# A change to a kernel

A Trainium2 kernel in raw Bass for eight cores. Each change is traced through the code before it is run; then its result is given, and at the end why.

## The inputs

From the reference program:

~~~python
D_MODEL = 1024
BATCH = 8
SEQ = 4096
DEPTH = 1
D_RNN = 1024
RNN_BLOCKS = 16
RNN_BLOCK_W = D_RNN // RNN_BLOCKS
CONV_W = 4
LRU_C = 8.0
N_Q_HEADS = 16
N_KV_HEADS = 4
GROUP = N_Q_HEADS // N_KV_HEADS
HEAD_DIM = 64
D_ATTN = N_Q_HEADS * HEAD_DIM
D_KV = N_KV_HEADS * HEAD_DIM
WINDOW = 128
BLOCK = 128
ALIBI_MAX_BIAS = 8.0
N_BRANCH = 2
EPS = 1e-6
SPLIT_SIZES = (D_RNN, D_RNN, D_ATTN, D_KV, D_KV, D_ATTN, N_BRANCH * D_MODEL)
D_IN = sum(SPLIT_SIZES)
SPLIT_POINTS = tuple(int(v) for v in np.cumsum(SPLIT_SIZES)[:-1])
def setup_inputs(seed: int = 0) -> dict:
    key = jax.random.key(seed)
    ks = jax.random.split(key, 16)
    f32 = jnp.float32
    x = jax.random.normal(ks[0], (BATCH, SEQ, D_MODEL), f32)
    pre_norm_g = 1.0 + 0.05 * jax.random.normal(ks[1], (DEPTH, D_MODEL), f32)
    w_in = jax.random.normal(ks[2], (DEPTH, D_MODEL, D_IN), f32) * D_MODEL ** -0.5
    b_gate = 0.01 * jax.random.normal(ks[3], (DEPTH, N_BRANCH * D_MODEL), f32)
    conv_w = jax.random.normal(ks[4], (DEPTH, CONV_W, D_RNN), f32) * CONV_W ** -0.5
    conv_b = 0.01 * jax.random.normal(ks[5], (DEPTH, D_RNN), f32)
    w_rg_a = jax.random.normal(ks[6], (DEPTH, RNN_BLOCKS, RNN_BLOCK_W, RNN_BLOCK_W), f32) * RNN_BLOCK_W ** -0.5
    b_rg_a = 0.01 * jax.random.normal(ks[7], (DEPTH, RNN_BLOCKS, RNN_BLOCK_W), f32)
    w_rg_x = jax.random.normal(ks[8], (DEPTH, RNN_BLOCKS, RNN_BLOCK_W, RNN_BLOCK_W), f32) * RNN_BLOCK_W ** -0.5
    b_rg_x = 0.01 * jax.random.normal(ks[9], (DEPTH, RNN_BLOCKS, RNN_BLOCK_W), f32)
    a0 = jax.random.uniform(ks[10], (DEPTH, D_RNN), f32, minval=0.9, maxval=0.999)
    a_base = a0 ** (1.0 / LRU_C)
    lru_lambda = jnp.log(a_base) - jnp.log1p(-a_base)
    attn_sinks = 0.5 * jax.random.normal(ks[11], (DEPTH, N_Q_HEADS), f32)
    w_rnn_out = jax.random.normal(ks[12], (DEPTH, D_RNN, D_MODEL), f32) * D_RNN ** -0.5
    w_attn_out = jax.random.normal(ks[13], (DEPTH, D_ATTN, D_MODEL), f32) * D_ATTN ** -0.5
    w_out = jax.random.normal(ks[14], (DEPTH, D_MODEL, D_MODEL), f32) * D_MODEL ** -0.5
    post_norm_g = 1.0 + 0.05 * jax.random.normal(ks[15], (DEPTH, D_MODEL), f32)
    return {"x": x, "pre_norm_g": pre_norm_g, "w_in": w_in, "b_gate": b_gate,
            "conv_w": conv_w, "conv_b": conv_b, "w_rg_a": w_rg_a, "b_rg_a": b_rg_a,
            "w_rg_x": w_rg_x, "b_rg_x": b_rg_x, "lru_lambda": lru_lambda,
            "attn_sinks": attn_sinks, "w_rnn_out": w_rnn_out, "w_attn_out": w_attn_out,
            "w_out": w_out, "post_norm_g": post_norm_g}
~~~

## The kernel

This version passes the check below. Parts that the changes do not touch are left out, as marked.

~~~python
import numpy as np
from contextlib import ExitStack
import concourse.bass as bass
import concourse.mybir as mybir
from concourse.bass_utils import run_bass_kernel_spmd
F32 = mybir.dt.float32
BF16 = mybir.dt.bfloat16
AF = mybir.ActivationFunctionType
ALU = mybir.AluOpType
D = 1024
T = 4096
TC = 512
# ... lines 13 to 24 left out
PV_QS = 80
PV_SINK = 88
PV_N = 104
SLOPES = [2.0 ** (-8.0 * (i + 1) / 16.0) for i in range(16)]
DC_HBA, DC_HBX, DC_HBG, DC_S, DC_HS, DC_NSINK = 0, 8, 16, 32, 40, 48
# ... lines 30 to 39 stand in the diff
def cast_of(piece):
    for i, (p0, p1) in enumerate(CASTS):
        if p0 <= piece < p1:
# ... lines 43 to 45 left out
def steps(nch):
    for tt in range(4):
        yield "Fs", 0, tt
    for tt in range(4):
        yield "Ft", 0, tt
    for n in range(nch + 1):
        rec, mer = n < nch, n > 0
        for i in range(8):
            if rec:
                yield "RX", n, i
# ... lines 56 to 83 left out
        fills = {
# ... lines 85 to 87 left out
            4: [[*nxt("Fs", 0)], [("AG", n, 4)], [("AG", n, 5)]],
            5: [[("AG", n, 6)], [("AG", n, 7)], [*out(2), *nxt("Fs", 1)]],
            6: [[*out(3)], [*nxt("Ft", 0), *nxt("Fs", 2)], [*nxt("Ft", 1), *nxt("Fs", 3)]],
            7: [[*out(4)], [*nxt("Ft", 2)], [*nxt("Ft", 3)]],
# ... lines 92 to 94 left out
        yield "K", n, 0
        yield "Q", n, 0
        yield "Q", n, 1
        yield "K", n, 1
        yield "GA", n, 7
        yield "S", n, 0
        yield "Q", n, 2
        yield "Q", n, 3
        yield "RS", n, 3
# ... lines 104 to 113 stand in the diff
            f = fills[u]
            if u < 8:
                yield "S", n, 2 * u
            yield "T", n, 2 * u - 2
            yield "T", n, 2 * u - 1
            yield from f[0]
# ... lines 120 to 131 stand in the diff
        yield "VP", n, 0
def ring_tiles(ph, ch, i):
    if ph == "GA":
        return [("ga", ch, i), ("gx", ch, i)]
    if ph == "ML":
# ... lines 137 to 163 stand in the diff
        return nc.dram_tensor(name, shape, F32, kind="ExternalInput").ap()
    x = inp("x", [T, D])
# ... lines 166 to 171 left out
    out = nc.dram_tensor("out", [T, D], F32, kind="ExternalOutput").ap()
    scr = nc.dram_tensor("scr", [NP, 128, 8, 256], BF16, kind="Internal").ap()
    sb = nc.alloc_sbuf_tensor
# ... lines 175 to 180 left out
    pv = sb("pv", [128, PV_N], F32)
    dc = sb("dc", [128, 64], F32)
    ident = sb("ident", [128, 128], BF16)
    identf = sb("identf", [128, 128], F32)
# ... lines 185 to 191 stand in the diff
    ygr = [sb("ygr%d" % i, [128, 8, TC], BF16) for i in range(2)]
    yga = sb("yga", [128, 8, TC], BF16)
    mrg = sb("mrg", [128, 8, TC], BF16)
    qT = sb("qT", [128, 8, TC], BF16)
# ... lines 196 to 205 stand in the diff
    cstate = sb("cstate", [128, 8, 4], F32)
    hstate = sb("hstate", [128, 8], F32)
    ssf = sb("ssf", [128, 4], F32)
    rstf = sb("rstf", [128, 4], F32)
# ... lines 210 to 222 stand in the diff
        return PTM[:, n % 2].rearrange("p a b -> p (a b)").bitcast(F32)[:, k * 512:(k + 1) * 512]
    def A(n):
        return AW[:, n % 4, :]
    def W(n):
        return AW[:, 4 + n % 4, :]
    order = list(steps(nch))
    ring = {}
    for ph, ch, i in order:
        for key in ring_tiles(ph, ch, i):
            t = len(ring)
# ... lines 233 to 246 stand in the diff
        S = {name: es.enter_context(nc.semaphore("s_" + name)) for name in SEMS}
        block = es.enter_context(nc.Block())
        def freed(key):
            return S["bank%d" % ring[key][1]]
        def wait_room(e, key):
            t, b, k = ring[key]
            if k:
                e.wait_ge(S["bank%d" % b], k)
        def wait_tile(e, key):
            e.wait_ge(S["tiles"], ring[key][0] + 1)
        def wait_read(e, key):
            t, b, k = ring[key]
            e.wait_ge(S["bank%d" % b], k + 1)
        @block.sync
        def _(e):
            e.dma_start(out=pv[:], in_=pvec).then_inc(S["ld_pv"], 16)
            issued = 0
            def load_x(ch, tt):
                N = ch * 4 + tt
                if N >= 2:
                    e.wait_ge(S["h"], N - 1)
# ... lines 268 to 279 stand in the diff
                            e.wait_ge(S["tiles"], last_tile[issued - NRING] + 1)
                        s = issued % NRING
                        e.dma_start(out=wring[s][:], in_=scr[uses[issued]]).then_inc(S["ws%d" % s], 16)
# ... lines 283 to 290 left out
                elif ph == "S" and i == 4 and ch + 1 < nch:
                    load_x(ch + 1, 0)
                    load_x(ch + 1, 1)
# ... lines 294 to 313 stand in the diff
                wait_room(e, key)
                for d in range(8):
# ... lines 316 to 322 stand in the diff
                        wait_read(e, ("Ft", ch, tt))
                project(("RX", ch, i), weights("RX", ch, i), i % 2, hT[ch % 2])
            def RG(ch, i):
                project(("RG", ch, i), weights("RG", ch, i), i % 2, hT[ch % 2])
            def K(ch, i):
                project(("K", ch, i), weights("K", ch, i), i, hT[ch % 2])
            def Q(ch, i):
                project(("Q", ch, i), weights("Q", ch, i), i % 2, hT[ch % 2])
            def V(ch, i):
                ws = weights("V", ch, i)
                wait_room(e, ("V", ch, i))
                for k in range(2):
                    t0 = (2 * i + k) * 128
                    for d in range(8):
                        ins = e.matmul(bank(("V", ch, i))[:, k * 256:(k + 1) * 256], lhsT=hT[ch % 2][:, d, t0:t0 + 128],
                                       rhs=ws[:, d, :], start=(d == 0), stop=(d == 7))
                ins.then_inc(S["tiles"], 1)
            def GA(ch, c):
# ... lines 341 to 346 left out
                e.matmul(bank(("ga", ch, c))[:], lhsT=wga[:, c, :], rhs=cvb[n % 2][:], start=True, stop=True).then_inc(S["tiles"], 1)
                wait_room(e, ("gx", ch, c))
                e.matmul(bank(("gx", ch, c))[:], lhsT=wgx[:, c, :], rhs=cvb[n % 2][:], start=True, stop=True).then_inc(S["tiles"], 1)
            def Sc(ch, k):
                u, h = k // 2, k % 2
                p, b = u // 4, u % 4
                H = ch * 16 + k
                wait_read(e, ("Q", ch, 4 * p + 2 * h))
                wait_read(e, ("Q", ch, 4 * p + 2 * h + 1))
                wait_read(e, ("K", ch, p))
                for r in range(2):
                    if H:
                        e.wait_ge(S["stt"], 4 * (H - 1) + 2 * r + 2)
                    pr = slice(r * 64, (r + 1) * 64)
                    for jj in range(2):
                        ins = e.matmul(SB[r][:, jj * 256:(jj + 1) * 256], lhsT=qT[pr, 4 * p + 2 * h + jj, b * 128:(b + 1) * 128],
                                       rhs=kbuf[p][pr, b * 128:b * 128 + 256], start=True, stop=True)
# ... lines 364 to 370 stand in the diff
                    for kb in range(2):
                        c0 = ((i // 2 * 2 + kb) * 2 + i % 2) * 128
                        ins = e.transpose(bb[:, c0:c0 + 128], P(H)[:, i, kb * 128:(kb + 1) * 128], ident[:])
                ins.then_inc(S["tiles"], 1)
            def PV(ch, u):
                p, b = u // 4, u % 4
                if u == 0:
                    wait_read(e, ("V", ch, 0))
                    wait_read(e, ("V", ch, 1))
                wait_read(e, ("T", ch, 2 * u))
                wait_read(e, ("T", ch, 2 * u + 1))
# ... lines 382 to 390 stand in the diff
                project(("ml", ch, 2 * m), ws, 0, hT[ch % 2])
                project(("ml", ch, 2 * m + 1), ws, 1, hT[ch % 2])
            def MO(ch, m):
                ws = weights("MO", ch, m)
                if m == 0:
                    e.wait_ge(S["ygr"], ch * 8 + 8)
# ... lines 397 to 403 stand in the diff
                if ch == 0 and k == 0:
                    e.wait_ge(S["ld_wo"], 16)
                if k == 0:
                    e.wait_ge(S["mrg"], ch * 8 + 8)
                wait_room(e, ("O", ch, k))
                for m in range(8):
                    ins = e.matmul(bank(("O", ch, k))[:], lhsT=mrg[:, m, tt * 128:(tt + 1) * 128], rhs=wo[:, m, hf * 512:(hf + 1) * 512],
                                   start=(m == 0), stop=(m == 7))
                ins.then_inc(S["tiles"], 1)
            def Ft(ch, tt):
                N = ch * 4 + tt
                e.wait_ge(S["h"], N + 1)
                if N == 0:
                    e.wait_ge(S["ident"], 1)
                wait_room(e, ("Ft", ch, tt))
                bb = bank(("Ft", ch, tt))[:].bitcast(BF16)
                for d in range(8):
                    ins = e.transpose(bb[:, d * 128:(d + 1) * 128], hb[N % 2][:, d * 128:(d + 1) * 128], ident[:])
                ins.then_inc(S["tiles"], 1)
            e.wait_ge(S["setup_v"], 1)
            for ph, ch, i in order:
                if ph == "RX":
                    RX(ch, i)
                elif ph == "RG":
                    RG(ch, i)
                elif ph == "GA":
                    GA(ch, i)
                elif ph == "K":
                    K(ch, i)
                elif ph == "Q":
                    Q(ch, i)
                elif ph == "V":
                    V(ch, i)
                elif ph == "AG":
                    AG(ch, i)
                elif ph == "S":
                    Sc(ch, i)
                elif ph == "T":
# ... lines 442 to 447 stand in the diff
                    MO(ch, i)
                elif ph == "O":
                    O(ch, i)
                elif ph == "Ft":
                    Ft(ch, i)
        @block.scalar
        def _(e):
            e.wait_ge(S["ld_pv"], 16)
            e.activation(out=dc[:, DC_S:DC_S + 8], in_=pv[:, PV_LAM:PV_LAM + 8], func=AF.Exp, scale=-1.0).then_inc(S["setup_a"], 1)
            e.wait_ge(S["setup_a"], 1)
            e.activation(out=dc[:, DC_S:DC_S + 8], in_=dc[:, DC_S:DC_S + 8], func=AF.Ln, bias=1.0, scale=1.0).then_inc(S["setup_a"], 1)
            for ph, ch, i in order:
                if ph == "Fs":
                    N = ch * 4 + i
                    e.wait_ge(S["xt%d" % (N % 2)], 16 * (N // 2 + 1))
                    if N >= 2:
                        wait_tile(e, ("Ft", (N - 2) // 4, (N - 2) % 4))
# ... lines 465 to 467 left out
                elif ph == "Ft":
                    wait_tile(e, ("Ft", ch, i))
                    if ch >= 2 and i == 0:
                        wait_tile(e, ("ml", ch - 2, 15))
                    e.activation(out=hT[ch % 2][:, :, i * 128:(i + 1) * 128],
                                 in_=bank(("Ft", ch, i))[:].bitcast(BF16).rearrange("p (d t) -> p d t", d=8),
                                 func=AF.Identity).then_inc(freed(("Ft", ch, i)), 1)
                elif ph == "RX":
                    n = ch * 8 + i
                    wait_tile(e, ("RX", ch, i))
# ... lines 478 to 480 left out
                    e.activation(out=xr[n % 2][:, 3:3 + TC], in_=bank(("RX", ch, i))[:], func=AF.Identity).then_inc(freed(("RX", ch, i)), 1)
                elif ph == "CB":
# ... lines 483 to 486 left out
                    e.activation(out=cvb[n % 2][:], in_=cacc[n % 2][:], func=AF.Identity).then_inc(S["cvb"], 1)
                elif ph == "GA":
                    n = ch * 8 + i
                    if n == 0:
                        e.wait_ge(S["setup_v"], 2)
                    if n >= 4:
# ... lines 493 to 500 stand in the diff
                    wait_tile(e, ("gx", ch, i))
                    e.activation(out=W(n), in_=bank(("gx", ch, i))[:], func=AF.Tanh, scale=0.5,
                                 bias=dc[:, DC_HBX + i:DC_HBX + i + 1]).then_inc(freed(("gx", ch, i)), 1)
                    wait_read(e, ("ga", ch, i))
                    e.activation(out=A(n), in_=A(n), func=AF.Exp, scale=dc[:, DC_HS + i:DC_HS + i + 1],
                                 bias=dc[:, DC_HS + i:DC_HS + i + 1]).then_inc(S["a"], 1)
# ... lines 507 to 520 stand in the diff
                        e.wait_ge(S["kprev"], 2 * ch - 1 + i)
                    e.activation(out=kbuf[i][:, 128:128 + TC], in_=bank(("K", ch, i))[:], func=AF.Identity).then_inc(freed(("K", ch, i)), 1)
                elif ph == "Q":
                    wait_tile(e, ("Q", ch, i))
                    if ch:
                        e.wait_ge(S["s_full"], 32 * ch - (16 if i < 4 else 0))
                    e.activation(out=qT[:, i, :], in_=bank(("Q", ch, i))[:], func=AF.Identity,
                                 scale=pv[:, PV_QS + i:PV_QS + i + 1]).then_inc(freed(("Q", ch, i)), 1)
                elif ph == "V":
                    wait_tile(e, ("V", ch, i))
                    if ch:
                        e.wait_ge(S["vprev"], ch)
                    e.activation(out=vbuf[:, 1 + 2 * i:3 + 2 * i, :], in_=bank(("V", ch, i))[:].rearrange("p (t d) -> p t d", t=2),
                                 func=AF.Identity).then_inc(freed(("V", ch, i)), 1)
                elif ph == "AG":
                    wait_tile(e, ("AG", ch, i))
                    e.wait_ge(S["ygr"], ch * 8 + 8)
                    e.wait_ge(S["hst"], ch * 8 + 8)
                    e.activation(out=AW[:, i, :], in_=bank(("AG", ch, i))[:], func=AF.Tanh, scale=0.5).then_inc(S["agt"], 1)
                elif ph == "S":
                    H = ch * 16 + i
# ... lines 542 to 554 stand in the diff
                    if U >= 2:
                        wait_tile(e, ("PV", (U - 2) // 8, (U - 2) % 8))
                    if ch:
                        e.wait_ge(S["mrg"], ch * 8)
# ... lines 559 to 564 stand in the diff
                        e.wait_ge(S["mrg"], n - 1)
                    if i < 2:
                        wait_tile(e, ("PV", ch, 7))
                    for k in range(2):
                        wait_tile(e, ("ml", ch, 2 * i + k))
                        e.activation(out=M(n, k), in_=bank(("ml", ch, 2 * i + k))[:], func=AF.Tanh, scale=0.5,
                                     bias=dc[:, DC_HBG + k * 8 + i:DC_HBG + k * 8 + i + 1]).then_inc(freed(("ml", ch, 2 * i + k)), 1)
                elif ph == "O":
                    N, hf = ch * 4 + i // 2, i % 2
                    k = 2 * N + hf
                    wait_tile(e, ("O", ch, i))
# ... lines 576 to 579 left out
                    e.activation(out=junk[:], in_=bank(("O", ch, i))[:], func=AF.Square,
                                 accum_out=sso[:, N % 2 * 2 + hf:N % 2 * 2 + hf + 1]).then_inc(S["osq"], 1)
        @block.vector
        def _(e):
# ... lines 584 to 587 left out
            e.memset(vbuf[:, 0, :], 0.0)
            e.memset(cstate[:], 0.0)
            e.memset(hstate[:], 0.0).then_inc(S["setup_v"], 1)
            e.wait_ge(S["identf"], 2)
            e.tensor_copy(out=ident[:], in_=identf[:]).then_inc(S["ident"], 1)
# ... lines 593 to 601 stand in the diff
                            op0=ALU.mult).then_inc(S["setup_v"], 1)
            for ph, ch, i in order:
                if ph == "Fs":
                    N = ch * 4 + i
# ... lines 606 to 608 left out
                    e.scalar_tensor_tensor(out=hb[N % 2][:], in0=xt[N % 2][:], scalar=rstf[:, N % 4:N % 4 + 1], in1=gpre[:],
                                           op0=ALU.mult, op1=ALU.mult).then_inc(S["h"], 1)
                elif ph == "CV":
                    n = ch * 8 + i
                    wait_read(e, ("RX", ch, i))
                    e.wait_ge(S["xrh"], n + 1)
                    e.wait_ge(S["cv0"], n + 1)
                    for k in (2, 1, 0):
                        ins = e.scalar_tensor_tensor(out=cacc[n % 2][:], in0=xr[n % 2][:, k:k + TC],
                                                     scalar=pv[:, PV_CW + i * 4 + k:PV_CW + i * 4 + k + 1],
                                                     in1=cacc[n % 2][:], op0=ALU.mult, op1=ALU.add)
                        if k == 2:
                            ins.then_inc(S["cva"], 1)
                            e.wait_ge(S["cva"], n + 1)
                        elif k == 1:
                            ins.then_inc(S["cvb_"], 1)
                            e.wait_ge(S["cvb_"], n + 1)
                        else:
                            ins.then_inc(S["cv"], 1)
                elif ph == "GA":
# ... lines 629 to 631 left out
                    e.scalar_tensor_tensor(out=W(n), in0=W(n), scalar=1.0, in1=cacc[n % 2][:], op0=ALU.add,
                                           op1=ALU.mult).then_inc(S["w"], 1)
# ... lines 634 to 640 stand in the diff
                    e.wait_ge(S["u"], n + 1)
                    if ch:
                        e.wait_ge(S["hst"], n - 7)
                    e.tensor_tensor_scan(out=W(n), data0=A(n), data1=W(n), initial=hstate[:, i:i + 1],
                                         op0=ALU.mult, op1=ALU.add).then_inc(S["y"], 1)
                    e.wait_ge(S["y"], n + 1)
                    e.tensor_copy(out=hstate[:, i:i + 1], in_=W(n)[:, TC - 1:TC]).then_inc(S["hst"], 1)
# ... lines 648 to 654 stand in the diff
                    e.wait_ge(S["agt"], k + 1)
                    e.scalar_tensor_tensor(out=AW[:, i, :], in0=AW[:, i, :], scalar=1.0, in1=bank(("AG", ch, i))[:], op0=ALU.add,
                                           op1=ALU.mult).then_inc(freed(("AG", ch, i)), 1)
                elif ph == "S":
                    H = ch * 16 + i
                    u, h, s = i // 2, i % 2, H % 2
                    p = u // 4
# ... lines 662 to 668 stand in the diff
                        e.wait_ge(S["s_full"], 2 * H + k // 2 + 1)
# ... lines 670 to 705 stand in the diff
                        wait_tile(e, ("mo", ch, 2 * i + k))
                        wait_read(e, ("ml", ch, 2 * i + k))
                        e.scalar_tensor_tensor(out=M(n, k), in0=M(n, k), scalar=1.0, in1=bank(("mo", ch, 2 * i + k))[:], op0=ALU.add,
                                               op1=ALU.mult).then_inc(freed(("mo", ch, 2 * i + k)), 1)
                elif ph == "O":
# ... lines 711 to 715 left out
                    e.wait_ge(S["osq"], 2 * N + hf + 1)
                    e.tensor_tensor(out=ot[N % 2][:, hf * 512:(hf + 1) * 512], in0=bank(("O", ch, i))[:],
# ... lines 718 to 727 stand in the diff
            e.wait_ge(S["identf"], 1)
            e.affine_select(out=identf[:], in_=identf[:], pattern=[[-1, 128]], compare_op=ALU.not_equal, fill=1.0, base=0,
# ... lines 730 to 736 left out
            e.wait_ge(S["setup_v"], 1)
            e.wait_ge(S["ld_pv"], 16)
            for ph, ch, i in order:
                if ph == "Fs":
                    N = ch * 4 + i
# ... lines 742 to 749 left out
                elif ph == "RX":
# ... lines 751 to 756 left out
                    wait_read(e, ("RX", ch, i))
                    e.wait_ge(S["xrh"], n + 1)
                    e.tensor_copy(out=cstate[:, i, 0:3], in_=xr[n % 2][:, TC:TC + 3]).then_inc(S["cst"], 1)
                elif ph == "CV":
# ... lines 761 to 764 left out
                    e.tensor_scalar(out=cacc[n % 2][:], in0=xr[n % 2][:, 3:3 + TC], scalar1=pv[:, PV_CW + i * 4 + 3:PV_CW + i * 4 + 4],
                                    scalar2=pv[:, PV_CB + i:PV_CB + i + 1], op0=ALU.mult, op1=ALU.add).then_inc(S["cv0"], 1)
                elif ph == "GA":
                    n = ch * 8 + i
                    e.wait_ge(S["a"], n + 1)
                    if n >= 4:
# ... lines 771 to 782 stand in the diff
                    e.tensor_copy(out=kbuf[i][:, 0:128], in_=kbuf[i][:, TC:TC + 128]).then_inc(S["kprev"], 1)
                elif ph == "VP":
                    wait_tile(e, ("PV", ch, 7))
                    wait_read(e, ("V", ch, 1))
                    e.tensor_copy(out=vbuf[:, 0, :], in_=vbuf[:, 4, :]).then_inc(S["vprev"], 1)
                elif ph == "MO":
                    n = ch * 8 + i
                    wait_read(e, ("mo", ch, 2 * i))
                    wait_read(e, ("mo", ch, 2 * i + 1))
                    if ch and i == 0:
                        wait_tile(e, ("O", ch - 1, 7))
                    e.tensor_tensor(out=mrg[:, i, :], in0=M(n, 0), in1=M(n, 1), op=ALU.add).then_inc(S["mrg"], 1)
                elif ph == "O" and i % 2:
                    N = ch * 4 + i // 2
                    s = sso[:, 4 + N % 4:5 + N % 4]
# ... lines 798 to 801 left out
                    e.tensor_tensor(out=s, in0=sso[:, k:k + 1], in1=sso[:, k + 1:k + 2], op=ALU.add).then_inc(S["ssr"], 1)
                    e.wait_ge(S["ssr"], N + 1)
                    e.tensor_scalar(out=s, in0=s, scalar1=1.0 / D, scalar2=4.0 * EPS, op0=ALU.mult, op1=ALU.add).then_inc(S["ssr1"], 1)
# ... lines 805 to 808 left out
def _layouts(pre_norm_g, w_in, b_gate, conv_w, conv_b, w_rg_a, b_rg_a, w_rg_x, b_rg_x,
             lru_lambda, attn_sinks, w_rnn_out, w_attn_out, w_out, post_norm_g):
    f = np.float32
    W = np.ascontiguousarray(w_in[0], dtype=f)
    Wd = W.reshape(8, 128, 6656)
    o_rx, o_rg, o_q, o_k, o_v, o_ag, o_ml = 0, 1024, 2048, 3072, 3328, 3584, 4608
    def cols(c0, n):
        return Wd[:, :, c0:c0 + n].transpose(1, 0, 2)
# ... lines 817 to 833 stand in the diff
    wO = np.ascontiguousarray(w_out[0].reshape(8, 128, 1024).transpose(1, 0, 2), dtype=f)
    wG = np.zeros((2, 128, 8, 128), f)
# ... lines 836 to 839 left out
    pvec = np.zeros((128, PV_N), f)
    pvec[:, PV_CW:PV_CW + 32] = conv_w[0].reshape(4, 8, 128).transpose(2, 1, 0).reshape(128, 32)
    pvec[:, PV_CB:PV_CB + 8] = conv_b[0].reshape(8, 128).T
    pvec[:, PV_BA:PV_BA + 8] = b_rg_a[0].reshape(8, 128).T
    pvec[:, PV_BX:PV_BX + 8] = b_rg_x[0].reshape(8, 128).T
    pvec[:, PV_LAM:PV_LAM + 8] = lru_lambda[0].reshape(8, 128).T
    pvec[:, PV_BG:PV_BG + 16] = b_gate[0].reshape(16, 128).T
# ... lines 847 to 877 left out
~~~

## The check

Each version is built for the chip and then run in the instruction-level simulator with its race detector on. The run must end, and the outputs must be finite and agree with the reference within bounds. A version can fail by a data race, a semaphore race, a deadlock, NaN or inf, wrong values, a read of memory that it has not written, or a refusal by the build. The simulator fills memory that was never written with NaN and refuses most reads of bytes that still belong to an earlier tile.

## Change 1, to the kernel above

~~~diff
--- before.py
+++ after.py
@@ -30,10 +30,10 @@
 P_RX, P_RG, P_K, P_V, P_Q, P_AG, P_ML, P_MO = 0, 4, 8, 9, 10, 14, 18, 26
 SEMS = """setup_v setup_a identf ident tiles bank0 bank1 bank2 bank3 bank4 bank5
  ld_pv ld_gpre ld_gpost ld_dmask ld_wga ld_wgx ld_wo
- ws0 ws1 ws2 ws3 ws4 ws5 xt0 xt1 xres0 xres1 xres2 st0 st1 st2
+ ws0 ws1 ws2 ws3 ws4 ws5 xt0 xt1 xres0 xres1 st0 st1
  ssf rs1 rstf h
  xrh cst cv0 cva cvb_ cv cvb a e2 w hm u y hst tg ygr
- agt s_full stt ex rc nrm snk kprev vprev
+ agt s_full stt ex rc snk yg kprev vprev
  mrg osq ssr ssr1 ssr2 ob""".split() + ["cast%d" % i for i in range(15)]
 CASTS = [(0, 1), (4, 5), (1, 2), (5, 6), (2, 3), (6, 7), (3, 4), (7, 8), (8, 10), (10, 12), (12, 14), (14, 18), (18, 22), (22, 26),
          (26, 34)]
@@ -104,10 +104,8 @@
         yield "S", n, 1
         yield "RG", n, 6
         yield "V", n, 0
-        yield "N", n, 0
         yield "RY", n, 6
         yield "V", n, 1
-        yield "N", n, 1
         yield "RG", n, 7
         yield "RY", n, 7
         for u in range(1, 9):
@@ -120,12 +118,9 @@
             if u < 8:
                 yield "S", n, 2 * u + 1
             yield from f[1]
-            if u < 8:
-                yield "N", n, 2 * u
             yield "PV", n, u - 1
             yield from f[2]
-            if u < 8:
-                yield "N", n, 2 * u + 1
+            yield "YT", n, u - 1
             if u == 4:
                 yield "KP", n, 0
         yield "KP", n, 1
@@ -137,27 +132,27 @@
         return [("ml", ch, 2 * i), ("ml", ch, 2 * i + 1)]
     if ph == "MO":
         return [("mo", ch, 2 * i), ("mo", ch, 2 * i + 1)]
-    if ph in ("RX", "RG", "K", "Q", "V", "AG", "T", "PV", "O", "Ft"):
+    if ph in ("RX", "RG", "K", "Q", "V", "AG", "T", "PV", "YT", "O", "Ft"):
         return [(ph, ch, i)]
     return []
 def pieces_of(ph, i):
     if ph == "RX":
-        return P_RX + i // 2
+        return [P_RX + i // 2]
     if ph == "RG":
-        return P_RG + i // 2
+        return [P_RG + i // 2]
     if ph == "K":
-        return P_K
+        return [P_K]
     if ph == "V":
-        return P_V
+        return [P_V]
     if ph == "Q":
-        return P_Q + i // 2
+        return [P_Q + i // 2]
     if ph == "AG":
-        return P_AG + i // 2
+        return [P_AG + i // 4 * 2, P_AG + i // 4 * 2 + 1]
     if ph == "ML":
-        return P_ML + i
+        return [P_ML + i]
     if ph == "MO":
-        return P_MO + i
-    return None
+        return [P_MO + i]
+    return []
 def build_program(nch=NCH):
     nc = bass.Bass("TRN2", target_bir_lowering=False)
     def inp(name, shape):
@@ -185,7 +180,7 @@
     wring = [sb("wring%d" % i, [128, 8, 256], BF16) for i in range(NRING)]
     xt = [sb("xt%d" % i, [128, 1024], F32) for i in range(2)]
     hb = [sb("hb%d" % i, [128, 1024], BF16) for i in range(2)]
-    xres = [sb("xres%d" % i, [128, 1024], F32) for i in range(3)]
+    xres = [sb("xres%d" % i, [128, 1024], F32) for i in range(2)]
     ot = [sb("ot%d" % i, [128, 1024], F32) for i in range(2)]
     junk = sb("junk", [128, 512], BF16)
     hT = [sb("hT%d" % i, [128, 8, TC], BF16) for i in range(2)]
@@ -196,10 +191,12 @@
     kbuf = [sb("kbuf%d" % p, [128, 128 + TC], BF16) for p in range(2)]
     vbuf = sb("vbuf", [128, 5, 256], BF16)
     SC = [sb("SC%d" % i, [128, 4, 257], F32) for i in range(2)]
-    PE_ = sb("probs", [128, 4, 4, 256], BF16)
+    probs = sb("probs", [128, 4, 4, 258], BF16)
+    yo = [sb("yo%d" % i, [128, 512], F32) for i in range(2)]
+    yg = [sb("yg%d" % i, [128, 512], BF16) for i in range(2)]
     PTM = sb("PTM", [128, 2, 4, 512], BF16)
     AW = sb("AW", [128, 8, TC], F32)
-    TG = [sb("TG%d" % i, [128, TC], F32) for i in range(3)]
+    TG = [sb("TG%d" % i, [128, TC], F32) for i in range(2)]
     xr = [sb("xr%d" % i, [128, 3 + TC], F32) for i in range(2)]
     cacc = [sb("cacc%d" % i, [128, TC], F32) for i in range(2)]
     cvb = [sb("cvb%d" % i, [128, TC], BF16) for i in range(2)]
@@ -210,13 +207,13 @@
     sso = sb("sso", [128, 8], F32)
     nhalf = sb("nhalf", [128, 1], F32)
     nm = [sb("nm%d" % i, [128, 4], F32) for i in range(2)]
-    den = [sb("den%d" % i, [128, 4], F32) for i in range(2)]
-    rden = [sb("rden%d" % i, [128, 4], F32) for i in range(2)]
+    den = [sb("den%d" % i, [128, 8], F32) for i in range(2)]
+    rden = [sb("rden%d" % i, [128, 8], F32) for i in range(2)]
     BK = [nc.alloc_psum_tensor("bk%d" % i, [128, 512], F32) for i in range(6)]
     SB = [nc.alloc_psum_tensor("sbk%d" % i, [128, 512], F32) for i in range(2)]
-    e2 = PE_[:].rearrange("p a b c -> p (a b c)").bitcast(F32)
+    e2 = probs[:].rearrange("p a b c -> p a (b c)").bitcast(F32)
     def P(H):
-        return PE_[:, H % 4]
+        return probs[:, H % 4]
     def PT(U):
         return PTM[:, U % 2]
     def M(n, k):
@@ -233,14 +230,12 @@
             ring[key] = (t, t % 6, t // 6)
     uses, use_of, last_tile = [], {}, []
     for ph, ch, i in order:
-        p = pieces_of(ph, i)
-        if p is None:
-            continue
-        if (ch, p) not in use_of:
-            use_of[ch, p] = len(uses)
-            uses.append(p)
-            last_tile.append(0)
-        last_tile[use_of[ch, p]] = ring[ring_tiles(ph, ch, i)[-1]][0]
+        for p in pieces_of(ph, i):
+            if (ch, p) not in use_of:
+                use_of[ch, p] = len(uses)
+                uses.append(p)
+                last_tile.append(0)
+            last_tile[use_of[ch, p]] = ring[ring_tiles(ph, ch, i)[-1]][0]
     def bank(key):
         return BK[ring[key][1]]
     with ExitStack() as es:
@@ -268,12 +263,11 @@
                 e.dma_start(out=xt[N % 2][:], in_=x[N * 128:(N + 1) * 128, :]).then_inc(S["xt%d" % (N % 2)], 16)
             def load_res(ch, tt):
                 N = ch * 4 + tt
-                if N >= 3:
-                    e.wait_ge(S["st%d" % (N % 3)], 16 * (N // 3))
-                e.dma_start(out=xres[N % 3][:], in_=x[N * 128:(N + 1) * 128, :]).then_inc(S["xres%d" % (N % 3)], 16)
+                if N >= 2:
+                    e.wait_ge(S["st%d" % (N % 2)], 16 * (N // 2))
+                e.dma_start(out=xres[N % 2][:], in_=x[N * 128:(N + 1) * 128, :]).then_inc(S["xres%d" % (N % 2)], 16)
             for ph, ch, i in order:
-                p = pieces_of(ph, i)
-                if p is not None:
+                for p in pieces_of(ph, i):
                     while issued < min(use_of[ch, p] + NRING, len(uses)):
                         e.wait_ge(S["cast%d" % cast_of(uses[issued])], 16)
                         if issued >= NRING:
@@ -294,20 +288,20 @@
                 elif ph == "Ft" and ch and i < 2:
                     load_x(ch, i + 2)
                 elif ph == "ML" and i == 6:
-                    for tt in range(3):
-                        load_res(ch, tt)
+                    load_res(ch, 0)
+                    load_res(ch, 1)
                 elif ph == "O" and i % 2:
                     N = ch * 4 + i // 2
                     e.wait_ge(S["ob"], N + 1)
-                    e.dma_start(out=out[N * 128:(N + 1) * 128, :], in_=xres[N % 3][:]).then_inc(S["st%d" % (N % 3)], 16)
-                    if i // 2 == 0:
-                        load_res(ch, 3)
-            for s in range(3):
-                e.wait_ge(S["st%d" % s], 16 * ((nch * 4 - s + 2) // 3))
+                    e.dma_start(out=out[N * 128:(N + 1) * 128, :], in_=xres[N % 2][:]).then_inc(S["st%d" % (N % 2)], 16)
+                    if i // 2 < 2:
+                        load_res(ch, i // 2 + 2)
+            for s in range(2):
+                e.wait_ge(S["st%d" % s], 16 * nch * 2)
         @block.tensor
         def _(e):
-            def weights(ph, ch, i):
-                k = use_of[ch, pieces_of(ph, i)]
+            def weights(ph, ch, i, j=0):
+                k = use_of[ch, pieces_of(ph, i)[j]]
                 e.wait_ge(S["ws%d" % (k % NRING)], 16 * (k // NRING + 1))
                 return wring[k % NRING]
             def project(key, ws, j, rhs):
@@ -316,7 +310,14 @@
                     ins = e.matmul(bank(key)[:], lhsT=ws[:, d, j * 128:(j + 1) * 128], rhs=rhs[:, d, :], start=(d == 0), stop=(d == 7))
                 ins.then_inc(S["tiles"], 1)
             def AG(ch, i):
-                project(("AG", ch, i), weights("AG", ch, i), i % 2, hT[ch % 2])
+                t0 = i % 4 * 128
+                wait_room(e, ("AG", ch, i))
+                for k in range(2):
+                    ws = weights("AG", ch, i, k)
+                    for d in range(8):
+                        ins = e.matmul(bank(("AG", ch, i))[:, k * 256:(k + 1) * 256], lhsT=hT[ch % 2][:, d, t0:t0 + 128],
+                                       rhs=ws[:, d, :], start=(d == 0), stop=(d == 7))
+                ins.then_inc(S["tiles"], 1)
             def RX(ch, i):
                 if i == 0:
                     for tt in range(4):
@@ -364,7 +365,7 @@
                     ins.then_inc(S["s_full"], 1)
             def Tr(ch, k):
                 H = ch * 16 + k
-                e.wait_ge(S["nrm"], 4 * (H + 1))
+                e.wait_ge(S["ex"], 4 * (H + 1))
                 wait_room(e, ("T", ch, k))
                 bb = bank(("T", ch, k))[:].bitcast(BF16)
                 for i in range(4):
@@ -382,9 +383,19 @@
                 wait_room(e, ("PV", ch, u))
                 for r in range(2):
                     c0 = (2 * p + r) * 64
-                    for kb in range(2):
-                        ins = e.matmul(bank(("PV", ch, u))[r * 64:(r + 1) * 64, :], lhsT=vbuf[:, b + kb, c0:c0 + 64],
-                                       rhs=PT(u)[:, r * 2 + kb, :], start=(kb == 0), stop=(kb == 1))
+                    for j in range(4):
+                        o0 = (4 * r + j) * 64
+                        for kb in range(2):
+                            ins = e.matmul(bank(("PV", ch, u))[:, o0:o0 + 64], lhsT=PT(u)[:, r * 2 + kb, j * 128:(j + 1) * 128],
+                                           rhs=vbuf[:, b + kb, c0:c0 + 64], start=(kb == 0), stop=(kb == 1))
+                ins.then_inc(S["tiles"], 1)
+            def YT(ch, u):
+                U = ch * 8 + u
+                e.wait_ge(S["yg"], U + 1)
+                wait_room(e, ("YT", ch, u))
+                bb = bank(("YT", ch, u))[:].bitcast(BF16)
+                for c in range(4):
+                    ins = e.transpose(bb[:, c * 128:(c + 1) * 128], yg[U % 2][:, c * 128:(c + 1) * 128], ident[:])
                 ins.then_inc(S["tiles"], 1)
             def ML(ch, m):
                 ws = weights("ML", ch, m)
@@ -397,7 +408,7 @@
                 project(("mo", ch, 2 * m), ws, 0, ygr[ch % 2])
                 if m == 0:
                     for u in range(8):
-                        wait_read(e, ("PV", ch, u))
+                        wait_read(e, ("YT", ch, u))
                 project(("mo", ch, 2 * m + 1), ws, 1, yga)
             def O(ch, k):
                 tt, hf = k // 2, k % 2
@@ -442,6 +453,8 @@
                     Tr(ch, i)
                 elif ph == "PV":
                     PV(ch, i)
+                elif ph == "YT":
+                    YT(ch, i)
                 elif ph == "ML":
                     ML(ch, i)
                 elif ph == "MO":
@@ -493,8 +506,7 @@
                         e.wait_ge(S["ygr"], n - 3)
                         e.wait_ge(S["hst"], n - 3)
                     if ch and i < 4:
-                        for u in range(8):
-                            wait_read(e, ("PV", ch - 1, u))
+                        e.wait_ge(S["yg"], 8 * ch)
                     wait_tile(e, ("ga", ch, i))
                     e.activation(out=A(n), in_=bank(("ga", ch, i))[:], func=AF.Tanh, scale=0.5,
                                  bias=dc[:, DC_HBA + i:DC_HBA + i + 1]).then_inc(freed(("ga", ch, i)), 1)
@@ -507,14 +519,14 @@
                 elif ph == "RS":
                     n = ch * 8 + 2 * i
                     e.wait_ge(S["e2"], n + 2)
-                    v = e2[:, n % 4 * 512:n % 4 * 512 + 1024]
+                    v = e2[:, n % 4:n % 4 + 2, 0:512]
                     e.activation(out=v, in_=v, func=AF.Sqrt, scale=-0.25, bias=0.25).then_inc(S["hm"], 1)
                 elif ph == "RG":
                     n = ch * 8 + i
                     wait_tile(e, ("RG", ch, i))
-                    if n >= 3:
-                        e.wait_ge(S["ygr"], n - 2)
-                    e.activation(out=TG[n % 3][:], in_=bank(("RG", ch, i))[:], func=AF.Tanh, scale=0.5).then_inc(S["tg"], 1)
+                    if n >= 2:
+                        e.wait_ge(S["ygr"], n - 1)
+                    e.activation(out=TG[n % 2][:], in_=bank(("RG", ch, i))[:], func=AF.Tanh, scale=0.5).then_inc(S["tg"], 1)
                 elif ph == "K":
                     wait_tile(e, ("K", ch, i))
                     if ch:
@@ -542,13 +554,20 @@
                     s = H % 2
                     if H == 0:
                         e.wait_ge(S["setup_v"], 2)
-                    if H >= 2:
-                        e.wait_ge(S["snk"], H - 1)
-                        e.wait_ge(S["rc"], H - 1)
+                    u, h = i // 2, i % 2
+                    U = ch * 8 + u
+                    if U >= 2:
+                        e.wait_ge(S["rc"], U - 1)
+                    if H >= 4:
+                        wait_tile(e, ("T", (H - 4) // 16, (H - 4) % 16))
+                    if i < 4:
+                        e.wait_ge(S["u"], ch * 8 + (8 if i >= 2 else 6))
+                    e.wait_ge(S["snk"], H // 8 * 2 + h + 1)
                     for k in range(4):
+                        c = 4 * (k // 2) + 2 * h + k % 2
                         e.wait_ge(S["stt"], 4 * H + k + 1)
-                        e.activation(out=SC[s][:, k, :], in_=SC[s][:, k, :], func=AF.Exp, scale=-1.0, bias=nm[s][:, k:k + 1],
-                                     accum_out=den[s][:, k:k + 1]).then_inc(S["ex"], 1)
+                        e.activation(out=P(H)[:, k, 0:257], in_=SC[s][:, k, :], func=AF.Exp, scale=-1.0, bias=nm[s][:, k:k + 1],
+                                     accum_out=den[U % 2][:, c:c + 1]).then_inc(S["ex"], 1)
                 elif ph == "T":
                     U, h = ch * 8 + i // 2, i % 2
                     wait_tile(e, ("T", ch, i))
@@ -559,6 +578,14 @@
                     e.activation(out=PT(U)[:, :, h * 256:(h + 1) * 256],
                                  in_=bank(("T", ch, i))[:].bitcast(BF16).rearrange("p (a b) -> p a b", a=4),
                                  func=AF.Identity).then_inc(freed(("T", ch, i)), 1)
+                elif ph == "YT":
+                    p, b = i // 4, i % 4
+                    wait_tile(e, ("YT", ch, i))
+                    if ch and i == 0:
+                        wait_tile(e, ("mo", ch - 1, 15))
+                    e.activation(out=yga[:, 4 * p:4 * p + 4, b * 128:(b + 1) * 128],
+                                 in_=bank(("YT", ch, i))[:].bitcast(BF16)[:, 0:512].rearrange("p (j q) -> p j q", j=4),
+                                 func=AF.Identity).then_inc(freed(("YT", ch, i)), 1)
                 elif ph == "ML":
                     n = ch * 8 + i
                     if n >= 2:
@@ -593,9 +620,6 @@
             e.wait_ge(S["ld_pv"], 16)
             e.tensor_scalar(out=dc[:, DC_HBA:DC_HBA + 16], in0=pv[:, PV_BA:PV_BA + 16], scalar1=0.5, scalar2=None, op0=ALU.mult)
             e.tensor_scalar(out=dc[:, DC_HBG:DC_HBG + 16], in0=pv[:, PV_BG:PV_BG + 16], scalar1=0.5, scalar2=None, op0=ALU.mult)
-            for h in range(2):
-                e.tensor_scalar(out=SC[h][:, :, 256:257], in0=pv[:, PV_SINK + 4 * h:PV_SINK + 4 * h + 4].rearrange("p (a b) -> p a b", b=1),
-                                scalar1=-1.0, scalar2=None, op0=ALU.mult)
             e.tensor_scalar(out=dc[:, DC_NSINK:DC_NSINK + 16], in0=pv[:, PV_SINK:PV_SINK + 16], scalar1=-1.0, scalar2=None, op0=ALU.mult)
             e.wait_ge(S["setup_a"], 2)
             e.tensor_scalar(out=dc[:, DC_HS:DC_HS + 8], in0=dc[:, DC_S:DC_S + 8], scalar1=-4.0, scalar2=None,
@@ -634,7 +658,7 @@
                 elif ph == "RG":
                     n = ch * 8 + i
                     e.wait_ge(S["tg"], n + 1)
-                    e.scalar_tensor_tensor(out=TG[n % 3][:], in0=TG[n % 3][:], scalar=1.0, in1=bank(("RG", ch, i))[:], op0=ALU.add,
+                    e.scalar_tensor_tensor(out=TG[n % 2][:], in0=TG[n % 2][:], scalar=1.0, in1=bank(("RG", ch, i))[:], op0=ALU.add,
                                            op1=ALU.mult).then_inc(freed(("RG", ch, i)), 1)
                 elif ph == "RY":
                     n = ch * 8 + i
@@ -648,7 +672,7 @@
                     wait_read(e, ("RG", ch, i))
                     if ch >= 2:
                         wait_tile(e, ("mo", ch - 2, 14))
-                    e.scalar_tensor_tensor(out=ygr[ch % 2][:, i, :], in0=TG[n % 3][:], scalar=0.5, in1=W(n), op0=ALU.mult,
+                    e.scalar_tensor_tensor(out=ygr[ch % 2][:, i, :], in0=TG[n % 2][:], scalar=0.5, in1=W(n), op0=ALU.mult,
                                            op1=ALU.mult).then_inc(S["ygr"], 1)
                 elif ph == "AG":
                     k = ch * 8 + i
@@ -662,7 +686,12 @@
                     if H == 0:
                         e.wait_ge(S["ld_dmask"], 16)
                     if H >= 2:
-                        e.wait_ge(S["nrm"], 4 * (H - 1))
+                        e.wait_ge(S["ex"], 4 * (H - 1))
+                    if u % 4 == 0:
+                        c0 = DC_NSINK + 8 * p + 4 * h
+                        if H == 0:
+                            e.wait_ge(S["setup_v"], 2)
+                        e.tensor_copy(out=SC[s][:, :, 256:257], in_=dc[:, c0:c0 + 4].rearrange("p (a b) -> p a b", b=1)).then_inc(S["snk"], 1)
                     msk = dmask[:, 1, :] if ch == 0 and u % 4 == 0 else dmask[:, 0, :]
                     for k in range(4):
                         hd = 8 * p + 4 * h + k
@@ -670,36 +699,25 @@
                         e.tensor_tensor_reduce(out=SC[s][:, k, 0:256], in0=SB[k // 2][:, k % 2 * 256:(k % 2 + 1) * 256], in1=msk,
                                                scale=-SLOPES[head(p, h, k)], scalar=dc[:, DC_NSINK + hd:DC_NSINK + hd + 1],
                                                op0=ALU.add, op1=ALU.min, accum_out=nm[s][:, k:k + 1]).then_inc(S["stt"], 1)
-                elif ph == "N":
-                    H = ch * 16 + i
-                    u, h, s = i // 2, i % 2, H % 2
-                    e.wait_ge(S["ex"], 4 * (H + 1))
-                    if H >= 2:
-                        e.wait_ge(S["nrm"], 4 * (H - 1))
-                    e.reciprocal(out=rden[s][:], in_=den[s][:]).then_inc(S["rc"], 1)
-                    e.wait_ge(S["rc"], H + 1)
-                    if H >= 4:
-                        wait_tile(e, ("T", (H - 4) // 16, (H - 4) % 16))
-                    if i < 4:
-                        e.wait_ge(S["u"], ch * 8 + (8 if i >= 2 else 6))
-                    for k in range(4):
-                        e.tensor_scalar(out=P(H)[:, k, :], in0=SC[s][:, k, 0:256], scalar1=rden[s][:, k:k + 1], scalar2=None,
-                                        op0=ALU.mult).then_inc(S["nrm"], 1)
-                    pn = ((u + 1) % 8) // 4
-                    e.tensor_copy(out=SC[s][:, :, 256:257],
-                                  in_=dc[:, DC_NSINK + 8 * pn + 4 * h:DC_NSINK + 8 * pn + 4 * h + 4].rearrange("p (a b) -> p a b", b=1)
-                                  ).then_inc(S["snk"], 1)
                 elif ph == "PV":
-                    p, b = i // 4, i % 4
+                    p, b, U = i // 4, i % 4, ch * 8 + i
+                    e.wait_ge(S["ex"], 8 * (U + 1))
+                    if U >= 2:
+                        wait_read(e, ("PV", (U - 2) // 8, (U - 2) % 8))
+                    e.reciprocal(out=rden[U % 2][:], in_=den[U % 2][:]).then_inc(S["rc"], 1)
+                    e.wait_ge(S["rc"], U + 1)
                     wait_tile(e, ("PV", ch, i))
-                    for j in range(4):
-                        wait_read(e, ("AG", ch, 4 * p + j))
-                    if ch and i == 0:
-                        wait_tile(e, ("mo", ch - 1, 15))
-                    e.scalar_tensor_tensor(out=yga[:, 4 * p:4 * p + 4, b * 128:(b + 1) * 128],
-                                           in0=bank(("PV", ch, i))[:].rearrange("p (j q) -> p j q", j=4), scalar=0.5,
-                                           in1=AW[:, 4 * p:4 * p + 4, b * 128:(b + 1) * 128], op0=ALU.mult,
-                                           op1=ALU.mult).then_inc(freed(("PV", ch, i)), 1)
+                    if U >= 2:
+                        e.wait_ge(S["yg"], U - 1)
+                    e.tensor_tensor(out=yo[U % 2][:].rearrange("p (a b) -> p a b", a=8), in0=bank(("PV", ch, i))[:].rearrange("p (a b) -> p a b", a=8),
+                                    in1=rden[U % 2][:].rearrange("p (a b) -> p a b", b=1).broadcast_to([128, 8, 64]),
+                                    op=ALU.mult).then_inc(freed(("PV", ch, i)), 1)
+                    wait_read(e, ("PV", ch, i))
+                    wait_read(e, ("AG", ch, i))
+                    if U >= 2:
+                        wait_tile(e, ("YT", (U - 2) // 8, (U - 2) % 8))
+                    e.scalar_tensor_tensor(out=yg[U % 2][:], in0=yo[U % 2][:], scalar=0.5, in1=AW[:, i, :], op0=ALU.mult,
+                                           op1=ALU.mult).then_inc(S["yg"], 1)
                 elif ph == "MO":
                     n = ch * 8 + i
                     for k in range(2):
@@ -718,10 +736,10 @@
                                     in1=gpost[:, hf * 512:(hf + 1) * 512], op=ALU.mult).then_inc(freed(("O", ch, i)), 1)
                     if hf == 1:
                         e.wait_ge(S["ssr2"], N + 1)
-                        e.wait_ge(S["xres%d" % (N % 3)], 16 * (N // 3 + 1))
+                        e.wait_ge(S["xres%d" % (N % 2)], 16 * (N // 2 + 1))
                         wait_read(e, ("O", ch, i - 1))
                         wait_read(e, ("O", ch, i))
-                        e.scalar_tensor_tensor(out=xres[N % 3][:], in0=ot[N % 2][:], scalar=sso[:, 4 + N % 4:5 + N % 4], in1=xres[N % 3][:],
+                        e.scalar_tensor_tensor(out=xres[N % 2][:], in0=ot[N % 2][:], scalar=sso[:, 4 + N % 4:5 + N % 4], in1=xres[N % 2][:],
                                                op0=ALU.mult, op1=ALU.add).then_inc(S["ob"], 1)
         @block.gpsimd
         def _(e):
@@ -771,12 +789,12 @@
                         e.wait_ge(S["u"], n - 3)
                     if ch and i < 4:
                         wait_tile(e, ("T", ch - 1, 15))
-                    e.tensor_tensor(out=e2[:, n % 4 * 512:n % 4 * 512 + 512], in0=A(n), in1=A(n), op=ALU.mult).then_inc(S["e2"], 1)
+                    e.tensor_tensor(out=e2[:, n % 4, 0:512], in0=A(n), in1=A(n), op=ALU.mult).then_inc(S["e2"], 1)
                 elif ph == "RY":
                     n = ch * 8 + i
                     e.wait_ge(S["hm"], ch * 4 + i // 2 + 1)
                     e.wait_ge(S["w"], n + 1)
-                    e.tensor_tensor(out=W(n), in0=W(n), in1=e2[:, n % 4 * 512:n % 4 * 512 + 512], op=ALU.mult).then_inc(S["u"], 1)
+                    e.tensor_tensor(out=W(n), in0=W(n), in1=e2[:, n % 4, 0:512], op=ALU.mult).then_inc(S["u"], 1)
                 elif ph == "KP":
                     e.wait_ge(S["s_full"], 32 * ch + 16 * (i + 1))
                     wait_read(e, ("K", ch, i))
@@ -817,17 +835,15 @@
     def headcols(o, t):
         p, j = t // 4, t % 4
         return [cols(o + (8 * p + j) * 64, 64), cols(o + (8 * p + 4 + j) * 64, 64)]
-    perm = np.concatenate([np.arange(hd * 64, hd * 64 + 64) for t in range(8)
-                           for hd in (8 * (t // 4) + t % 4, 8 * (t // 4) + 4 + t % 4)])
     wr = w_rnn_out[0].reshape(8, 128, 1024).transpose(1, 0, 2)
-    wa = w_attn_out[0][perm].reshape(8, 128, 1024).transpose(1, 0, 2)
+    wa = w_attn_out[0].reshape(8, 128, 1024).transpose(1, 0, 2)
     def cat(parts):
         return np.concatenate(parts, axis=2)
     pieces = [cols(o_rx + k * 256, 256) for k in range(4)]
     pieces += [cols(o_rg + k * 256, 256) for k in range(4)]
     pieces += [cols(o_k, 256), cols(o_v, 256)]
     pieces += [cat(headcols(o_q, 2 * k) + headcols(o_q, 2 * k + 1)) for k in range(4)]
-    pieces += [cat(headcols(o_ag, 2 * k) + headcols(o_ag, 2 * k + 1)) for k in range(4)]
+    pieces += [cols(o_ag + k * 256, 256) for k in range(4)]
     pieces += [cat([cols(o_ml + m * 128, 128), cols(o_ml + 1024 + m * 128, 128)]) for m in range(8)]
     pieces += [cat([wr[:, :, m * 128:(m + 1) * 128], wa[:, :, m * 128:(m + 1) * 128]]) for m in range(8)]
     wP = np.stack(pieces).astype(f)
~~~

### Trace

1. Hunks in order.
 - Semaphores: `xres2`, `st2`, `nrm` go; `yg` comes.
 - `steps`: the N phases go; `YT(u-1)` comes after `f[2]`.
 - `ring_tiles`: YT takes one bank tile. `pieces_of` returns lists; AG names two pieces.
 - Buffers: xres 3→2, TG 3→2, probs rows 256→258, new `yo` and `yg`, den/rden 4→8 columns, `e2` becomes [128,4,516] F32.
 - Sync: `uses` loop, xres modulo 2.
 - Tensor: AG and PV become token-major, YT transposes, `Tr` waits `ex`.
 - Scalar: GA waits `yg`; RS view; TG modulo 2; S writes P; YT copies into `yga`.
 - Vector: SC sink setup, N and old PV replaced. Gpsimd: `e2` index. Host: `wa` and AG pieces in natural order.

2. Space. xres frees 4096 B and TG 2048 B; `yo` takes 4096 and `yg` 2048; probs grows 64 and den plus rden 64. The net is +128 B per partition. The full total cannot be formed from the printed lines.

3. Head layout. `Sc` puts (r, jj) at k = 2r+jj with j = 2h+jj. Exp writes den column `4 * (k // 2) + 2 * h + k % 2` = 4r+j. For h=0 these are 0,1,4,5; for h=1 they are 2,3,6,7, so all eight are written. `Tr` places (r,kb,jj), and the copy offset `h * 256` makes PT's column j*128. PV writes `o0 = (4 * r + j) * 64`, queries on partitions. The query head is 8p+4r+j by `headcols`, so the channel is 512p+o0. AG tile i takes pieces 14+2p and 15+2p, columns 512p to 512p+511, tokens `i % 4 * 128`. YT chunk c goes to `yga[:, 4p+c]`, matching the unpermuted `wa`. Values agree.

4. PSUM flags. PV opens eight groups in one bank, each with start at kb=0, and finishes each before the next opens. The Trainium skill's PSUM page says a start clears the bank's bits but leaves data, so closed groups keep their sums. AG's two halves of eight matmuls are likewise sequential. YT fills 512 bf16 with contiguous, aligned transposes, and the reader takes `[:, 0:512]`.

5. Does exp overwrite P or e2 bytes still in use? P(H) uses slot H%4. For H≥4, `wait_tile(e, ("T", ...H-4))` covers the transposes. For the e2 alias, S0 and S1 touch slots 0 and 1, last used as e2 by n=4 and 5: u ≥ 8ch+6 includes both. S2 and S3 take slots 2 and 3 and wait 8ch+8. RS3 between S0 and S1 works on slots 2 and 3 only. In the other direction, gpsimd GA waits T(ch-1,15), and T waits all exps through `ex`. E2's 512 floats fit in a slot of 516. No overlap remains.

6. Can that new wait on Scalar close a cycle? S0 stands ahead of RS3, but u=8ch+6 needs RY 5, whose `hm` comes from RS2. Lines 95 to 113 show only RS3, RY6 and RY7, so RS2 and RY5 lie earlier, in lines left out. S2 follows RY7 and RS3. The waits point backwards in the order.

7. Sink column. Exp no longer writes SC, so column 256 persists. Vector copies it at u=0 and u=4 for both h. Counts: H=0→1, H=1→2, H=8→3, H=9→4. Scalar waits `H // 8 * 2 + h + 1`: H=0→1, H=7→2, H=8→3, H=127→32. The overwrite at H=8 waits `ex` 28, that is, exp of H=6, the last reader of SC[0]. DC_NSINK is ready: `setup_v` 2 fires on a later instruction of the same FIFO engine. The first exp therefore reads no unwritten column.

8. den and rden. Exp of U≥2 waits `rc` U-1, the reciprocal of U-2. The reciprocal waits `ex` 8(U+1), so both halves are in. rden reuse waits the freed PV tile of U-2, which its reader increments. At step u, S(2u) needs PV(u-2), issued at step u-1, while Vector's S(2u+1) needs exp of 2u-1, which asks only PV(u-3). No loop appears.

9. New Vector PV. In0 is PSUM, in1 a broadcast SBUF view: one PSUM input, legal. `yo` reuse waits `yg` U-1; reading `yo` follows `wait_read` of PV, incremented by its writer. AW[:, i] follows `wait_read` of AG i. `yg` reuse waits YT of U-2. For U=0 and 1 both buffers are fresh. Whether the AP object has `broadcast_to` is not shown by any printed line; that stays a small build risk.

10. AG order. Old PV 0 needed AG 0 to 3, so they precede PV 0; AG 4 and 5 come at u=4, AG 6 and 7 at u=5 before PV 4. Each new PV needs one of these, all earlier. GA of the next chunk overwrites AW after `yg` 8ch, the last AW reader of eight PVs.

11. Weight ring. At AG0 the second piece makes sync issue index use14+6, waiting last_tile[use14] = AG3. Could sync block something Tensor needs before AG3? Both AG pieces and the next four are already issued, and AG0 to AG3 sit before PV 0. For AG4 to AG7 the printed steps between hold S, T, PV, YT and KP, no weight use and no store. Slot reuse waits the last reader of both pieces.

12. Bank ring. Each YT tile is freed once by Scalar, each PV tile once by Vector; `wait_room` orders successive owners of a bank, so the mixed increments are serial. Tensor's YT waits `yg` U+1, from Vector PV of the same u, which needs only earlier phases. `yga` reuse waits mo(ch-1,15), and MO waits all eight YT reads.

13. xres with two slots. N=0 and 1 load freely. After store of N=0, load of N=2 waits st0 ≥ 16; N=4 waits st0 ≥ 32, stores 0 and 2. Final waits are 32*nch, two stores per slot per chunk. Vector's `16 * (N // 2 + 1)` matches. The load sits after the store in program order.

14. TG with two slots. RG n waits `ygr` n-1, so RY(n-2) must precede RG n. RG 6 and 7 follow RY 5. RG 2 to 5 sit in lines left out; this cannot be tested. Removed waits: `nrm` became `ex` wherever SC or P was guarded, old `rc`/`snk` guards served in-place SC, and the four-AG wait became one.

15. Forecast: a pass is expected. The riskiest new access is exp writing P over e2 bytes, closed by `e.wait_ge(S["u"], ch * 8 + (8 if i >= 2 else 6))`. What remains is a deadlock through an unseen RG/RY order, or a refused broadcast.

Verdict before the run: it passes the check (chance of passing: 77 in 100).

### Result

The version passed the check. It also gave the right result on a Trainium2 chip.

## Why change 1 passed

A near version failed with a data race:

~~~text
RaceCondition: Single-core race (core 0)
WRITE(probs) without proper synchronization with prior op READ(probs) which is Pool instruction #70, but this WRITE is only synchronized with Pool instructions through #69.
Prior Instruction I-21330 :  PL TensorTensor out=[dt.float32@AW_set+3072:[[4096, 128], [1, 512]]] in=[dt.float32@AW_set+3072:[[4096, 128], [1, 512]], dt.float32@probs_set+1024:[[2064, 128], [1, 512]]] op=AluOpType.mult  update:S[s_u]++1
[cut]
~~~

From that version to this one:

~~~diff
--- before.py
+++ after.py
@@ -212,5 +212,5 @@
     BK = [nc.alloc_psum_tensor("bk%d" % i, [128, 512], F32) for i in range(6)]
     SB = [nc.alloc_psum_tensor("sbk%d" % i, [128, 512], F32) for i in range(2)]
-    e2 = probs[:].rearrange("p a b c -> p (a b c)").bitcast(F32)
+    e2 = probs[:].rearrange("p a b c -> p a (b c)").bitcast(F32)
     def P(H):
         return probs[:, H % 4]
@@ -520,5 +520,5 @@
                     n = ch * 8 + 2 * i
                     e.wait_ge(S["e2"], n + 2)
-                    v = e2[:, n % 4 * 512:n % 4 * 512 + 1024]
+                    v = e2[:, n % 4:n % 4 + 2, 0:512]
                     e.activation(out=v, in_=v, func=AF.Sqrt, scale=-0.25, bias=0.25).then_inc(S["hm"], 1)
                 elif ph == "RG":
@@ -790,10 +790,10 @@
                     if ch and i < 4:
                         wait_tile(e, ("T", ch - 1, 15))
-                    e.tensor_tensor(out=e2[:, n % 4 * 512:n % 4 * 512 + 512], in0=A(n), in1=A(n), op=ALU.mult).then_inc(S["e2"], 1)
+                    e.tensor_tensor(out=e2[:, n % 4, 0:512], in0=A(n), in1=A(n), op=ALU.mult).then_inc(S["e2"], 1)
                 elif ph == "RY":
                     n = ch * 8 + i
                     e.wait_ge(S["hm"], ch * 4 + i // 2 + 1)
                     e.wait_ge(S["w"], n + 1)
-                    e.tensor_tensor(out=W(n), in0=W(n), in1=e2[:, n % 4 * 512:n % 4 * 512 + 512], op=ALU.mult).then_inc(S["u"], 1)
+                    e.tensor_tensor(out=W(n), in0=W(n), in1=e2[:, n % 4, 0:512], op=ALU.mult).then_inc(S["u"], 1)
                 elif ph == "KP":
                     e.wait_ge(S["s_full"], 32 * ch + 16 * (i + 1))
~~~

The riskiest place is the overlay of `e2` on `probs`. Each slot is now 4·258 bf16, that is 516 floats. The passing version indexes `e2[:, n % 4, 0:512]`, so value n stays in slot n % 4, and the guard on the exp, `e.wait_ge(S["u"], ch * 8 + (8 if i >= 2 else 6))`, covers what it overwrites. S0 and S1 write slots 0 and 1, last read by RY 4 and RY 5, which count 8ch+6 includes. S2 and S3 wait for all eight.

The near version flattened `e2` and kept the stride of 512. Its reported read, `probs_set+1024` with length 512 beside `AW_set+3072` (W with n % 4 = 2), covers floats 1024 to 1535. Slot 1 covers 516 to 1031, so floats 1024 to 1031 are shared. The printed part does not name the write, but of the exps that wait only for 8ch+6, those of S0 and S1, the k = 3 exp of S1, floats 903 to 1031, alone reaches these floats. Its wait of 8ch+6 stops at RY 5, and RS 3, ahead of S1 on Scalar, waits `e2` up to the square of GA 7; in the printed order Pool's next instruction after that square is RY 6, whose W has n % 4 = 2, which agrees with Pool #69 against #70. The deciding rule comes from the code: the guard counts by slot, so the view must have the slot's stride. The message confirms it.

The trace in hindsight. Step 5 decided it, with "E2's 512 floats fit in a slot of 516" beside the `u` counts.

Step 14 is false in part: "old `rc`/`snk` guards served in-place SC". The old `rc` wait guarded `den`, which the exp's `accum_out` rewrites and `reciprocal` reads; the new `rc` wait still does so.

Steps 6, 10, 11 and 14 rested partly on left-out lines: the places of RS2 and RY5, of AG 0 to 3, and "RG 6 and 7 follow RY 5". The result settles the doubts left open: `broadcast_to` was accepted, and the RG/RY order with two TG buffers does not deadlock.

To carry over. When a padded buffer is also viewed under another type, recompute the view's slot stride and compare each shared byte range with the semaphore count that guards it, since a guard counted by slot can fail once slots straddle, where its count does not include the last reader of a shared range.
